# A change to a kernel

A Trainium2 kernel in Tile. Each change is traced through the code before it is run; then its result is given, and at the end why.

## The inputs

From the reference program:

~~~python
D_MODEL = 1024
BATCH = 1
SEQ = 256
DEPTH = 1
CHUNK = 64
N_META = 16
BLOCK = math.gcd(N_META, CHUNK)
N_MIXERS = 2
N_LAYERS_A = (DEPTH + N_MIXERS - 1) // N_MIXERS
N_LAYERS_B = DEPTH // N_MIXERS
EPS = 1e-6
D_FF = 2816
A_HEADS = 8
A_DK = D_MODEL // 2 // A_HEADS
A_DV = D_MODEL // A_HEADS
A_CONV = 4
A_QK = A_HEADS * A_DK
A_V = A_HEADS * A_DV
A_COLS = 2 * A_QK + 2 * A_V + 2 * A_HEADS
B_HEADS = 8
B_DK = 128
B_DV = D_MODEL // B_HEADS
B_F = B_HEADS * B_DK
B_I = B_HEADS * B_DV
B_COLS = 2 * B_F + 2 * B_I
DEPTH_2 = 2
N_A_LAYERS = DEPTH_2 // 2
N_B_LAYERS = DEPTH_2 - N_A_LAYERS
NEG_INF = -1e30
GDN_QK_HEADS = 8
GDN_V_HEADS = 16
GDN_HEAD_DIM = 128
GDN_QK_DIM = GDN_QK_HEADS * GDN_HEAD_DIM
GDN_V_DIM = GDN_V_HEADS * GDN_HEAD_DIM
GDN_CONV_DIM = 2 * GDN_QK_DIM + GDN_V_DIM
GDN_IN_DIM = GDN_CONV_DIM + GDN_V_DIM + 2 * GDN_V_HEADS
GDN_CONV_WIDTH = 4
GDN_CHUNK = 64
SWA_Q_HEADS = 16
SWA_KV_HEADS = 4
SWA_GROUP = SWA_Q_HEADS // SWA_KV_HEADS
SWA_WINDOW = 128
def setup_inputs(seed=0):
    out = dict(first_inputs(seed))
    for name, value in second_inputs(seed + 1).items():
        if name != "x":
            out[name + "_2"] = value
    return out
def setup_inputs(seed=0):
    import zlib
    import numpy as np
    out = dict(_drawn_inputs(seed))
    spreads = {}
    factors = {'a_conv_b': 3.451,
     'a_norm_w_2': 4.205,
     'a_out_norm_w_2': 6.774,
     'kv_norm_w_2': 8.0,
     'b_norm_w_2': 8.0,
     'b_sinks_2': 197.091,
     'ffn_norm_w_2': 4.184,
     'ffn_conv_b_2': 4.063,
     'final_norm_w_2': 22.533,
     'rel_bias_table_2': 3.201}
    for name, (base, spread) in spreads.items():
        noise = np.random.default_rng([zlib.crc32(name.encode()), seed]).standard_normal(out[name].shape)
        drawn = base * np.exp(spread * noise) if base else spread * noise
        out[name] = jnp.asarray(drawn.astype(out[name].dtype))
    for name, factor in factors.items():
        out[name] = (out[name] * factor).astype(out[name].dtype)
    return out
~~~

## The kernel

This version passes the check below. Parts that the changes do not touch are left out, as marked.

~~~python
import math
from contextlib import ExitStack, contextmanager
import numpy as np
import concourse.bass as bass
import concourse.tile as tile
from concourse import mybir
from concourse._compat import with_exitstack
F32 = mybir.dt.float32
F32R = mybir.dt.float32r
I32 = mybir.dt.int32
AF = mybir.ActivationFunctionType
ALU = mybir.AluOpType
# ... lines 13 to 16 left out
KD = 8
NM = 16
SEQ = 256
TT = NM + SEQ
# ... lines 21 to 25 left out
AC_B = AC_W + 32
GC_W = AC_B + 8
FC_W = GC_W + 128
FC_B = FC_W + 2 * 132
WO_C = FC_B + 88
NCOL = WO_C + 1
K_ID = 0
K_TRI = 128
K_ML = 256
K_GD = 512
# ... lines 36 to 41 stand in the diff
    V, S, P_, T_ = nc.vector, nc.scalar, nc.gpsimd, nc.tensor
    const = ctx.enter_context(tc.tile_pool(name="const", bufs=1))
    wraw = ctx.enter_context(tc.tile_pool(name="wraw", bufs=4))
    wspl = ctx.enter_context(tc.tile_pool(name="wspl", bufs=5))
    act_p = ctx.enter_context(tc.tile_pool(name="act", bufs=1))
    wk = ctx.enter_context(tc.tile_pool(name="wk", bufs=2))
    sm = ctx.enter_context(tc.tile_pool(name="sm", bufs=2))
    pp = ctx.enter_context(tc.tile_pool(name="pp", bufs=1, space=PSUM))
    rot = [0]
    def ps_mm(tag=None):
        if tag is None:
            rot[0] += 1
            tag = "st" if rot[0] % 3 == 0 else "mm"
        return pp.tile([128, 512], F32, name=tag, tag=tag, bufs=2 if tag == "st" else 4)
    def ps_ax():
        return pp.tile([128, 512], F32, name="ax", tag="ax", bufs=2)
    state = {"next": 0, "half": {}, "extra": None, "end": 0}
    NH = 2 * w.shape[0]
    def load_half(u, eng=None):
        raw = wraw.tile([128, 1024], F32, name="raw", tag="raw")
        (eng or nc.sync).dma_start(out=raw, in_=w[u // 2, :, (u % 2) * 1024:(u % 2) * 1024 + 1024])
        pool = wspl
        if state["extra"] is not None and u < state["end"] and u % 8 in (1, 4, 7):
            pool = state["extra"]
        hi = pool.tile([128, 1024], F32R, name="whi", tag="whi")
# ... lines 67 to 69 left out
        V.tensor_tensor(out=lo, in0=raw, in1=hi.bitcast(F32), op=ALU.subtract)
        state["half"][u] = (hi, lo)
    @contextmanager
    def more_weights(first, tiles):
        with tc.tile_pool(name="wx", bufs=3) as pool:
            state["extra"], state["end"] = pool, (first + tiles) // 8
            yield
            state["extra"] = None
    def ahead(hf):
        while state["next"] < NH and state["next"] <= hf:
            load_half(state["next"])
            state["next"] += 1
    def wtile(base, i):
        t = base + i
        hf = t // 8
        ahead(hf + 2)
        hi, lo = state["half"][hf]
        c = (t % 8) * 128
        return hi[:, c:c + 128], lo[:, c:c + 128]
    h = act_p.tile([128, KD, TT], F32, name="h")
    xh = act_p.tile([128, KD, TT], F32R, name="xh")
    xl = act_p.tile([128, KD, TT], F32R, name="xl")
# ... lines 92 to 98 left out
    ident = kct[:, K_ID:K_ID + 128]
# ... lines 100 to 107 left out
    S.activation(out=dm0, in_=epsc[:, 0:1], func=AF.Silu)
# ... lines 109 to 112 left out
    lastsilu = [None]
    def gcol(i, k):
        return colt[:, G_COL + i * 8 + k:G_COL + i * 8 + k + 1]
    def mm3(ps, wt, x, first, last):
        hi, lo = wt
        xhh, xll = x
        T_.matmul(ps, hi, xhh, start=first, stop=False)
        T_.matmul(ps, hi, xll, start=False, stop=False)
        T_.matmul(ps, lo, xhh, start=False, stop=last)
    def proj_m(base, m, kt, rhs, T, tag=None):
        ps = ps_mm(tag)[:, :T]
        for k in range(kt):
            mm3(ps, wtile(base, m * kt + k), rhs(k), k == 0, k == kt - 1)
        return ps
    def proj(base, nm, kt, rhs, T, evac, group=0):
        m = 0
        if group:
            pss = [ps_mm()[:, :T] for _ in range(group)]
            for k in range(kt):
                xhh, xll = rhs(k)
                wts = [wtile(base, j * kt + k) for j in range(group)]
                for j in range(group):
                    T_.matmul(pss[j], wts[j][0], xhh, start=(k == 0), stop=False)
                for j in range(group):
                    T_.matmul(pss[j], wts[j][1], xhh, start=False, stop=False)
                for j in range(group):
                    T_.matmul(pss[j], wts[j][0], xll, start=False, stop=(k == kt - 1))
            for j in range(group):
                evac(j, pss[j])
            m = group
        for m in range(m, nm):
            evac(m, proj_m(base, m, kt, rhs, T))
    def rsqrt_dve(v, n, pool):
        y = pool.tile([128, n], F32, name="rq_y")
        t = pool.tile([128, n], F32, name="rq_t")
        V.tensor_scalar(out=t.bitcast(I32), in0=v.bitcast(I32), scalar1=1, scalar2=None,
                        op0=ALU.logical_shift_right)
        V.tensor_scalar(out=y.bitcast(I32), in0=t.bitcast(I32), scalar1=-1, scalar2=0x5f3759df,
                        op0=ALU.mult, op1=ALU.add)
        for _ in range(3):
# ... lines 153 to 157 left out
    class Norm:
        def __init__(self, T):
            self.T = T
            self.acc = wk.tile([128, TT], F32, name="acc", tag="acc", bufs=2)
            self.n = 0
        def add(self, src, warm=True):
            a = self.acc[:, :self.T]
            if self.n == 0:
                S.activation(out=a, in_=src, func=AF.Square)
            else:
                sq = wk.tile([128, TT], F32, name="sq", tag="sq", bufs=3)
                S.activation(out=sq[:, :self.T], in_=src, func=AF.Square)
                if self.n < KD - 1:
                    V.tensor_tensor(out=a, in0=a, in1=sq[:, :self.T], op=ALU.add)
                else:
                    self.last = sq
            self.n += 1
            if self.n == 4 and warm:
                d = sm.tile([128, 1], F32, name="dmy", tag="dmy")
                S.activation(out=d, in_=a[:, 0:1], func=AF.Sqrt)
        def finish(self, half=False, act=True):
            T = self.T
            offs = (0, NM, NM + 128) if T == TT else (0, 128)
            n = len(offs)
            c = 4.0 if half else 1.0
            sd = sm.tile([128, 3], F32, name="sd", tag="sd")
            pa = ps_ax()
# ... lines 185 to 188 left out
            ps = ps_ax()
            for i, o in enumerate(offs):
                T_.matmul(ps[:, i:i + 1], self.last[:, o:o + 128], ones[:, 0:1], start=True, stop=True)
            V.scalar_tensor_tensor(out=sd[:, :n], in0=ps[:, :n], scalar=c / D, in1=sd[:, :n],
# ... lines 193 to 199 left out
            pb = ps_ax()
            for i, o in enumerate(offs):
                wd = NM if (T == TT and i == 0) else 128
                T_.matmul(pb[:, o:o + wd], rt[:, i:i + 1].to_broadcast([128, 128]), ident[:, :wd],
                          start=True, stop=True)
            rb = wk.tile([128, TT], F32, name="rb", tag="rb", bufs=2)
# ... lines 206 to 208 left out
    def prep(k, gi, t0):
        hk = h[:, k, t0:]
        S.activation(out=xh[:, k, t0:], in_=hk, func=AF.Identity, scale=gcol(gi, k))
        V.scalar_tensor_tensor(out=xl[:, k, t0:], in0=hk, scalar=gcol(gi, k),
                               in1=xh[:, k, t0:].bitcast(F32), op0=ALU.mult, op1=ALU.subtract)
    def prep_full(k, gi, t0, rb):
        hk = h[:, k, t0:]
        T = TT - t0
        xn = wk.tile([128, TT], F32, name="xn", tag="sq", bufs=3)
        V.scalar_tensor_tensor(out=xn[:, :T], in0=hk, scalar=gcol(gi, k), in1=rb[:, :T],
                               op0=ALU.mult, op1=ALU.mult)
        S.copy(xh[:, k, t0:], xn[:, :T])
        V.tensor_tensor(out=xl[:, k, t0:], in0=xn[:, :T], in1=xh[:, k, t0:].bitcast(F32), op=ALU.subtract)
    def xrhs(t0):
        return lambda k: (xh[:, k, t0:], xl[:, k, t0:])
    def split(dh, dl, src):
        S.copy(dh, src)
        V.tensor_tensor(out=dl, in0=src, in1=dh.bitcast(F32), op=ALU.subtract)
    def done(name):
        if dbg is not None and name in dbg:
            nc.sync.dma_start(out=dbg[name], in_=h)
        return stop == name
    def down(base, kt, rhs, T, t0, post, fin, group=0):
        if post is None:
            def evac(m, ps):
                V.tensor_tensor(out=h[:, m, t0:], in0=ps, in1=h[:, m, t0:], op=ALU.add)
                fin(m)
            proj(base, KD, kt, rhs, T, evac, group)
            return
        gi, half = post
        nrm = Norm(T)
        with tc.tile_pool(name="yg", bufs=1) as yp:
            yg = yp.tile([128, KD, TT], F32, name="yg")
            def evac(m, ps):
                nrm.add(ps)
                S.activation(out=yg[:, m, :T], in_=ps, func=AF.Identity, scale=gcol(gi, m))
            proj(base, KD, kt, rhs, T, evac, group)
            _, rb = nrm.finish(half)
            for m in range(KD):
                t = wk.tile([128, TT], F32, name="t1", tag="t1", bufs=2)
                V.tensor_tensor(out=t[:, :T], in0=yg[:, m, :T], in1=(nrm.pb if m < 2 else rb)[:, :T], op=ALU.mult)
                V.tensor_tensor(out=h[:, m, t0:], in0=h[:, m, t0:], in1=t[:, :T], op=ALU.add)
                fin(m)
    def ffn(base, T, t0, rb, conv, post, fin, group=4):
        with tc.tile_pool(name="hid", bufs=1) as hp, more_weights(base, 66 * KD):
# ... lines 254 to 278 left out
    base = 0
# ... lines 280 to 288 left out
    _, rb = n0.finish(act=False)
# ... lines 290 to 295 left out
    ffn(base, TT, 0, rb, None, (1, True), fin, group=0)
# ... lines 297 to 302 left out
        V.scalar_tensor_tensor(out=a, in0=x, scalar=-1.0, in1=x, op0=ALU.mult, op1=ALU.max)
# ... lines 304 to 307 left out
        V.tensor_scalar(out=a, in0=e, scalar1=2.0, scalar2=None, op0=ALU.add)
        V.reciprocal(a, a)
        y = pool.tile([128, n], F32, name="lg_y")
        V.tensor_tensor(out=y, in0=e, in1=a, op=ALU.mult)
        V.tensor_tensor(out=a, in0=y, in1=y, op=ALU.mult)
        V.tensor_scalar(out=e, in0=a, scalar1=1.0 / 17.0, scalar2=None, op0=ALU.mult)
        for d in (15, 13, 11, 9, 7, 5, 3):
            V.scalar_tensor_tensor(out=e, in0=e, scalar=1.0 / d, in1=a, op0=ALU.add, op1=ALU.mult)
        V.scalar_tensor_tensor(out=e, in0=e, scalar=1.0, in1=y, op0=ALU.add, op1=ALU.mult)
# ... lines 317 to 323 left out
    with tc.tile_pool(name="ml", bufs=1) as mp, tc.tile_pool(name="mw", bufs=2) as mq, more_weights(base, 32 * KD):
# ... lines 325 to 334 left out
        def ev_qk(m, ps):
            c = (4, 5, 6, 7, 0, 1, 2, 3)[m]
            zr = wk.tile([128, TT], F32, name="zr", tag="fu0", bufs=2)
            V.tensor_tensor(out=zr, in0=ps, in1=rb, op=ALU.mult)
            wc = lambda tap: colt[:, AC_W + tap * 8 + c:AC_W + tap * 8 + c + 1]
            y = wk.tile([128, TT], F32, name="cy", tag="fu1", bufs=2)
            S.activation(out=y, in_=zr, func=AF.Identity, scale=wc(3), bias=colt[:, AC_B + c:AC_B + c + 1])
            for d in (1, 2, 3):
                V.scalar_tensor_tensor(out=y[:, d:], in0=zr[:, :TT - d], scalar=wc(3 - d), in1=y[:, d:],
                                       op0=ALU.mult, op1=ALU.add)
            lastsilu[0] = S.activation(out=qk[:, c, :], in_=y, func=AF.Silu)
        def ev_v(m, ps):
            vr = wk.tile([128, TT], F32, name="vr", tag="fu0", bufs=2)
            V.tensor_tensor(out=vr, in0=ps, in1=rb, op=ALU.mult)
            pt = ps_ax()
            T_.transpose(pt[:, 0:128], vr[:, NM:NM + 128], ident)
            T_.transpose(pt[:, 128:256], vr[:, NM + 128:], ident)
            T_.transpose(pt[:16, 256:384], vr[:, 0:NM], ident)
            S.copy(va[:, 1:3, m, 0:128], pt[:, 0:256].rearrange("p (a b) -> p a b", a=2))
            S.copy(va[:16, 0, m, 0:128], pt[:16, 256:384])
        proj(base, 4, KD, xrhs(0), TT, ev_v, group=4)
        def vp(m):
            ev_v(m, proj_m(base, vpos[m], KD, xrhs(0), TT))
        def kqp(m):
            ev_qk(m, proj_m(base, kqpos[m], KD, xrhs(0), TT))
# ... lines 360 to 363 left out
        psg = ps_ax()
        for k in range(KD):
            mm3(psg[:16, :TT], (gwh[:, k, :], gwl[:, k, :]), (xh[:, k, :], xl[:, k, :]), k == 0, k == KD - 1)
        gr = mp.tile([16, TT], F32, name="gr")
        V.tensor_tensor(out=gr, in0=psg[:16, :TT], in1=rb[:16, :], op=ALU.mult)
        kqp(0)
        vp(4)
        pgt = ps_ax()
        for i, (o, n) in enumerate(((0, 128), (NM, 128), (NM + 128, 128))):
            T_.transpose(pgt[:, i * 16:i * 16 + 16], gr[:, o:o + n], ident[:16, :16])
        V.tensor_tensor(out=g_sb, in0=pgt[:, 0:48].rearrange("p (a b) -> p a b", a=3),
                        in1=rowt[:, 0:16].unsqueeze(1).to_broadcast([128, 3, 16]), op=ALU.add)
# ... lines 376 to 380 left out
        V.tensor_scalar(out=fx, in0=fx, scalar1=0.0, scalar2=None, op0=ALU.min)
        V.scalar_tensor_tensor(out=lff, in0=lg, scalar=-2.0, in1=fx, op0=ALU.mult, op1=ALU.add)
        kqp(1)
        vp(5)
        psf = ps_ax()
# ... lines 386 to 394 left out
        V.scalar_tensor_tensor(out=G_[:16, 0, :], in0=psf[:16, 0:8], scalar=-1.0, in1=g_sb[:16, 0, 0:8],
                               op0=ALU.mult, op1=ALU.add)
        V.scalar_tensor_tensor(out=G_[:, 1:3, :], in0=psf[:, 8:24].rearrange("p (a b) -> p a b", a=2), scalar=-1.0,
                               in1=g_sb[:, 1:3, 0:8], op0=ALU.mult, op1=ALU.add)
        kqp(2)
        vp(6)
        pst = ps_ax()
        T_.transpose(pst[:8, 0:16], G_[:16, 0, :], ident[:16, :16])
        T_.transpose(pst[:8, 16:144], G_[:, 1, :], ident)
        T_.transpose(pst[:8, 144:272], G_[:, 2, :], ident)
        gt = mp.tile([8, TT], F32, name="gt")
        V.tensor_copy(gt, pst[:8, :TT])
        mt = mp.tile([8, TT], F32, name="mt")
        V.tensor_tensor_scan(out=mt, data0=gt, data1=gt, initial=0.0, op0=ALU.max, op1=ALU.max)
        kqp(3)
        vp(7)
        psm = ps_ax()
        for i in range(2):
            T_.transpose(psm[:, i * 8:i * 8 + 8], mt[:, NM + i * 128:NM + i * 128 + 128], ident[:8, :8])
# ... lines 414 to 416 left out
        def exp_after(ins):
            after(lastsilu[0], ins)
        def sc(hd):
# ... lines 420 to 422 left out
            pa = ps_ax()
            for i in range(2):
                T_.matmul(pa[:, i * 128:i * 128 + 128], M_[:, i, hd:hd + 1].to_broadcast([128, 128]), ident,
                          start=True, stop=True)
            T_.matmul(pa[:16, 256:512], kh[:, 0:NM], qh[:, NM:], start=True, stop=True)
# ... lines 428 to 432 left out
            exp_after(S.activation(out=wx, in_=wx, func=AF.Exp, scale=-1.0))
            wm = mq.tile([16, 256], F32, name="wm", tag="wm", bufs=3)
            exp_after(S.activation(out=wm, in_=pa[:16, 0:256], func=AF.Exp, scale=-1.0, bias=G_[:16, 0, hd:hd + 1]))
            pq = ps_mm()
            T_.matmul(pq[:, 0:256], kh[:, NM:NM + 128], qh[:, NM:], start=True, stop=True)
            T_.matmul(pq[:, 256:384], kh[:, NM + 128:], qh[:, NM + 128:], start=True, stop=True)
            V.scalar_tensor_tensor(out=wm, in0=pa[:16, 256:512], scalar=0.125, in1=wm, op0=ALU.mult, op1=ALU.mult)
            V.scalar_tensor_tensor(out=wx, in0=pq[:, 0:384], scalar=0.125, in1=wx, op0=ALU.mult, op1=ALU.mult)
            wms[hd], wxs[hd] = wm, wx
        def num(hd):
            wm, wx = wms.pop(hd), wxs.pop(hd)
            pn = ps_mm()
# ... lines 445 to 456 left out
            for i in range(2):
                S.activation(out=hb[:, i, :], in_=pnv[:, i, 0:128], func=AF.Copy, scale=dn[:, i:i + 1])
            pns[hd] = hb
        def fin_head(hd):
            hb = pns.pop(hd)
            pt = ps_ax()
            for i in range(2):
                T_.transpose(pt[:, i * 128:i * 128 + 128], hb[:, i, :], ident)
            y = mq.tile([128, 256], F32, name="my", tag="my")
            V.scalar_tensor_tensor(out=y, in0=ogs.pop(hd), scalar=1.0, in1=pt[:, 0:256], op0=ALU.add, op1=ALU.mult)
            split(hh[:, hd, :], hl[:, hd, :], y)
        def ogp(m):
            ps = proj_m(base, ogpos[m], KD, xrhs(NM), SEQ)
            t = wk.tile([128, TT], F32, name="ot", tag="fu0", bufs=2)
            V.tensor_tensor(out=t[:, :SEQ], in0=ps, in1=rb[:, NM:], op=ALU.mult)
            og = mq.tile([128, SEQ], F32, name="og", tag="og", bufs=6)
            S.activation(out=og, in_=t[:, :SEQ], func=AF.Tanh, scale=0.5)
# ... lines 474 to 478 left out
        V.tensor_tensor(out=em, in0=F_, in1=M_, op=ALU.add)
        exp_after(S.activation(out=em, in_=em, func=AF.Exp, scale=-1.0))
        V.tensor_scalar(out=em, in0=em, scalar1=2.0, scalar2=None, op0=ALU.mult)
# ... lines 482 to 493 left out
        down(base, 8, lambda k: (hh[:, k, :], hl[:, k, :]), SEQ, NM, (3, False), fin, group=4)
        base += 8 * KD
    if done("ml"):
        return
    _, rb = n2.finish()
    n3 = Norm(SEQ)
    ffn(base, SEQ, NM, rb, None, (5, True), lambda m: n3.add(h[:, m, NM:]))
    base += 66 * KD
    if done("ffn2"):
        return
    rt, rb = n3.finish()
    for k in range(KD):
        prep_full(k, 6, NM, rb)
    n4 = Norm(SEQ)
# ... lines 508 to 516 stand in the diff
        bah, bal = unit_r(), unit_r()
        split(bah, bal, bat)
        bah = bah.rearrange("p (a b) -> p a b", a=KD)
        bal = bal.rearrange("p (a b) -> p a b", a=KD)
        ud = [gdr.tile([128, 16, 128], F32, name=f"ud{i}") for i in range(2)]
        xd = [gdr.tile([128, 16, 128], F32, name=f"xd{i}") for i in range(2)]
# ... lines 523 to 533 stand in the diff
            wc = lambda tap: colt[:, GC_W + tap * 32 + c:GC_W + tap * 32 + c + 1]
            y = wk.tile([128, TT], F32, name="gy", tag="fu0", bufs=2)[:, :SEQ]
            S.activation(out=y, in_=ps, func=AF.Copy, scale=wc(3))
            for d in (1, 2, 3):
                V.scalar_tensor_tensor(out=y[:, d:], in0=ps[:, :SEQ - d], scalar=wc(3 - d), in1=y[:, d:],
                                       op0=ALU.mult, op1=ALU.add)
            return y
        def ev_qk(m, ps):
            y = conv4((m + 8) % 16, ps)
            dst = unit()
            (kT if m < 8 else qT)[m % 8] = dst
            lastsilu[0] = S.activation(out=dst, in_=y, func=AF.Silu)
            sq = wk.tile([128, TT], F32, name="sq", tag="sq", bufs=3)
            S.activation(out=sq[:, :SEQ], in_=dst, func=AF.Square)
            for i in range(2):
                T_.matmul(pss[:, i * 16 + m:i * 16 + m + 1], sq[:, i * 128:i * 128 + 128], ones[:, 0:1],
                          start=True, stop=True)
        proj(base, 16, KD, xrhs(NM), SEQ, ev_qk, group=4)
        psb = ps_ax()
        for k in range(KD):
            mm3(psb[:32, :SEQ], (bah[:, k, :], bal[:, k, :]), (xh[:, k, NM:], xl[:, k, NM:]), k == 0, k == KD - 1)
        bar = gp.tile([32, SEQ], F32, name="bar")
        S.copy(bar, psb[:32, :SEQ])
        pbt = ps_ax()
        for i in range(2):
            T_.transpose(pbt[:, i * 32:i * 32 + 32], bar[:, i * 128:i * 128 + 128], ident[:32, :32])
        bab = gp.tile([128, 2, 32], F32, name="bab")
        V.tensor_copy(bab, pbt[:, 0:64].rearrange("p (a b) -> p a b", a=2))
        ssk = gp.tile([128, 2, 8], F32, name="ssk")
        nq2 = gp.tile([128, 2, 8], F32, name="nq2")
        psv = pss[:, 0:32].rearrange("p (a b) -> p a b", a=2)
        V.tensor_scalar(out=ssk, in0=psv[:, :, 0:8], scalar1=EPS, scalar2=None, op0=ALU.add)
        V.tensor_scalar(out=nq2, in0=psv[:, :, 8:16], scalar1=EPS, scalar2=4.0 * 128.0 * EPS,
                        op0=ALU.add, op1=ALU.mult)
# ... lines 568 to 587 stand in the diff
        V.tensor_tensor(out=ax_, in0=bab[:, :, 16:32],
                        in1=rowt[:, 16:32].unsqueeze(1).to_broadcast([128, 2, 16]), op=ALU.add)
        axf = ax_.rearrange("p a b -> p (a b)")
        lg = lnsig(axf, 32, gp, lastsilu[0])
        V.tensor_scalar(out=axf, in0=axf, scalar1=0.0, scalar2=None, op0=ALU.max)
        V.scalar_tensor_tensor(out=axf, in0=lg, scalar=2.0, in1=axf, op0=ALU.mult, op1=ALU.add)
        ea = gp.tile([128, 16], F32, name="ea")
        ex(out=ea, in_=rowt[:, 32:48], func=AF.Exp)
        gg = gp.tile([128, 2, 16], F32, name="gg")
        V.scalar_tensor_tensor(out=gg, in0=ax_, scalar=-1.0, in1=ea.unsqueeze(1).to_broadcast([128, 2, 16]),
                               op0=ALU.mult, op1=ALU.mult)
        bt = gp.tile([128, 2, 16], F32, name="bt")
        ex(out=bt, in_=bab[:, :, 0:16], func=AF.Exp, scale=-1.0)
        btf = bt.rearrange("p a b -> p (a b)")
        V.tensor_scalar(out=btf, in0=btf, scalar1=1.0, scalar2=None, op0=ALU.add)
        V.reciprocal(btf, btf)
        cc = gp.tile([128, 2, 16], F32, name="cc")
        for i in range(2):
            V.tensor_tensor(out=cc[:, i, :].rearrange("p (a b) -> p a b", b=2),
                            in0=bt[:, i, :].rearrange("p (a b) -> p a b", b=2),
                            in1=rk2[:, i, :].unsqueeze(2).to_broadcast([128, 8, 2]), op=ALU.mult)
        cn = gp.tile([128, 2, 16], F32, name="cn")
        V.tensor_scalar(out=cn, in0=cc, scalar1=-1.0, scalar2=None, op0=ALU.mult)
        pgc = ps_ax()
        for i in range(2):
            T_.matmul(pgc[:, i * 16:i * 16 + 16], tri, gg[:, i, :], start=True, stop=True)
        T_.matmul(pgc[:, 32:48], ones, gg[:, 0, :], start=True, stop=True)
        gc = gp.tile([128, 2, 16], F32, name="gc")
        V.tensor_copy(gc, pgc[:, 0:32].rearrange("p (a b) -> p a b", a=2))
        gx = gp.tile([128, 16], F32, name="gx")
        V.tensor_tensor(out=gx, in0=pgc[:, 32:48], in1=gc[:, 0, :], op=ALU.subtract)
        U, N21, A, Vp, zs, hhs, hls = {}, {}, {}, {}, {}, {}, {}
        SU = 16 * 128
# ... lines 621 to 637 stand in the diff
                for i in range(2):
                    T_.matmul(pg[:, i * 128:i * 128 + 128], gc[:, i, vh:vh + 1].to_broadcast([128, 128]), ident,
                              start=True, stop=True)
                dc = gq.tile([128, 384], F32, name="dc", tag="dc", bufs=2)
                for i in range(2):
                    V.scalar_tensor_tensor(out=dc[:, i * 256:i * 256 + 128], in0=pg[:, i * 128:i * 128 + 128],
                                           scalar=gc[:, i, vh:vh + 1], in1=gd_mask, op0=ALU.subtract, op1=ALU.min)
                ex(out=dc[:, 128:256], in_=pg[:, 128:256], func=AF.Exp, bias=gx[:, vh:vh + 1])
# ... lines 646 to 684 stand in the diff
                def pv(t):
# ... lines 686 to 696 stand in the diff
                if n < 64:
                    for g in range(4):
                        T_.matmul(px[:, 256 + g * 64:256 + g * 64 + 64], Y[:, g, :], half(R, g, 0),
# ... lines 700 to 708 stand in the diff
                vh = 2 * q8 + j
# ... lines 710 to 737 stand in the diff
            rv = sm.tile([128, 4], F32, name="rv", tag="rv")
            V.scalar_tensor_tensor(out=rv.rearrange("p (j i) -> p j i", j=2),
                                   in0=ss.rearrange("p (j i) -> p j i", j=2), scalar=4.0 / 128.0,
                                   in1=nq2[:, :, q8].unsqueeze(1).to_broadcast([128, 2, 2]),
                                   op0=ALU.mult, op1=ALU.add)
# ... lines 743 to 781 stand in the diff
    for k in range(KD):
        prep_full(k, 9, NM, rb)
    n5 = Norm(SEQ)
    def fin(m):
        prep(m, 7, NM)
        n5.add(h[:, m, NM:])
    ffn(base, SEQ, NM, None, 0, None, fin)
    base += 66 * KD
    if done("ffn3"):
        return
    rt, rb = n5.finish()
    n6 = Norm(SEQ)
    with more_weights(base, 20 * KD), tc.tile_pool(name="at", bufs=1) as ap_, tc.tile_pool(name="aw", bufs=2) as aq, \
            tc.tile_pool(name="dr", bufs=1, space=DRAM) as dr:
# ... lines 796 to 802 left out
        pb = ps_ax()
        T_.matmul(pb[:16, 0:384], relt, kbt[:32, :], start=True, stop=True)
        bv = ap_.tile([16, 384], F32, name="bv")
        V.tensor_tensor(out=bv, in0=pb[:16, 0:384], in1=msk, op=ALU.add)
        dv_ = dr.tile([128, 16, 384], F32, name="dv_")
        nc.gpsimd.dma_start(out=dv_.rearrange("q h x -> h q x"),
                            in_=bv.unsqueeze(1).to_broadcast([16, 128, 384]))
# ... lines 810 to 813 left out
        vt = ap_.tile([128, 2, 256], F32, name="vt")
        hh = ap_.tile([128, 8, SEQ], F32R, name="ahh")
        hl = ap_.tile([128, 8, SEQ], F32R, name="ahl")
        def ev_kv(m, ps):
            if m < 2:
                V.tensor_tensor(out=kk[:, m, :], in0=ps, in1=rb[:, :SEQ], op=ALU.mult)
            else:
                t = wk.tile([128, TT], F32, name="vtt", tag="fu0")[:, :SEQ]
                S.copy(t, ps)
                pt = ps_ax()
                for i in range(2):
                    T_.transpose(pt[:, i * 128:i * 128 + 128], t[:, i * 128:i * 128 + 128], ident)
                for i in range(2):
                    S.activation(out=vt[:, i, (m - 2) * 128:(m - 2) * 128 + 128], in_=pt[:, i * 128:i * 128 + 128],
                                 func=AF.Copy, scale=rt[:, i:i + 1])
        proj(base, 4, KD, xrhs(NM), SEQ, ev_kv, group=4)
        base += 4 * KD
        for k in range(KD):
            prep(k, 8, NM)
        qts, pts = {}, {}
        def qp(m):
            ps = proj_m(base, m, KD, xrhs(NM), SEQ)
            qt = aq.tile([128, SEQ], F32, name="qt", tag="qt", bufs=2)
            V.tensor_tensor(out=qt, in0=ps, in1=rb[:, :SEQ], op=ALU.mult)
            qts[m] = qt
        def hq_of(m, hf):
            return (m if m < 4 else m + 4) + 4 * hf
        def sco(m):
            qt = qts.pop(m)
# ... lines 843 to 845 left out
            for hf in range(2):
                hq = h0 + 4 * hf
                p0 = 64 * hf
                kh = kk[p0:p0 + 64, hq // 8, :]
                qh = qt[p0:p0 + 64, :]
                ps_ = ps_mm()
# ... lines 852 to 858 left out
                V.reduce_max(out=mx[:, hf, 0:1], in_=s[:, 0:128], axis=AX.X)
                V.reduce_max(out=mx[:, hf, 1:2], in_=s[:, 128:384], axis=AX.X)
                ss.append(s)
# ... lines 862 to 864 left out
            for hf in range(2):
                hq = h0 + 4 * hf
                sk = rowt[:, 48 + hq:49 + hq]
                s = ss[hf]
                V.tensor_scalar(out=nm[:, hf, :], in0=mx[:, hf, :], scalar1=sk, scalar2=-1.0,
                                op0=ALU.max, op1=ALU.mult)
                S.activation(out=s[:, 0:128], in_=s[:, 0:128], func=AF.Exp, bias=nm[:, hf, 0:1],
                             accum_out=dn[:, hf, 0:1])
                S.activation(out=s[:, 128:384], in_=s[:, 128:384], func=AF.Exp, bias=nm[:, hf, 1:2],
                             accum_out=dn[:, hf, 1:2])
                S.activation(out=es[:, hf, :], in_=nm[:, hf, :], func=AF.Exp, bias=sk)
# ... lines 876 to 878 left out
        def pv(m):
            ss, dn = pts.pop(m)
            pTs = []
            for hf in range(2):
                pt = ps_ax()
                for i in range(3):
                    T_.transpose(pt[:, i * 128:i * 128 + 128], ss[hf][:, i * 128:i * 128 + 128], ident)
                pT = aq.tile([128, 384], F32, name="pT", tag="pT", bufs=3)
                S.copy(pT, pt[:, 0:384])
                pTs.append(pT)
            po = ps_mm()
            for hf in range(2):
                kv = hq_of(m, hf) // 4
                v0 = vt[:, 0, kv * 64:kv * 64 + 64]
                v1 = vt[:, 1, kv * 64:kv * 64 + 64]
                pT = pTs[hf]
                o0 = hf * 64
                T_.matmul(po[:, o0:o0 + 64], pT[:, 0:128], v0, start=True, stop=True)
                T_.matmul(po[:, 128 + o0:128 + o0 + 64], pT[:, 128:256], v0, start=True, stop=False)
                T_.matmul(po[:, 128 + o0:128 + o0 + 64], pT[:, 256:384], v1, start=False, stop=True)
            on = aq.tile([128, 256], F32, name="on", tag="on", bufs=2)
            V.tensor_tensor(out=on.rearrange("p (n f d) -> p n f d", n=2, f=2),
                            in0=po[:, 0:256].rearrange("p (n f d) -> p n f d", n=2, f=2),
                            in1=dn.rearrange("p f n -> p n f").unsqueeze(3).to_broadcast([128, 2, 2, 64]),
                            op=ALU.mult)
            px = ps_ax()
            for i in range(2):
                T_.transpose(px[:, i * 128:i * 128 + 128], on[:, i * 128:i * 128 + 128], ident)
# ... lines 907 to 918 left out
        down(base, 8, lambda k: (hh[:, k, :], hl[:, k, :]), SEQ, NM, None, lambda m: n6.add(h[:, m, NM:]), group=4)
        base += 8 * KD
    if done("attn"):
        return
    _, rb = n6.finish()
    for k in range(KD):
        prep_full(k, 10, NM, rb)
    n7 = Norm(SEQ)
    ffn(base, SEQ, NM, None, 1, None, lambda m: n7.add(h[:, m, NM:]))
    base += 66 * KD
    if done("ffn4"):
        return
    _, rb = n7.finish()
    for k in range(KD):
        o = wk.tile([128, TT], F32, name="o", tag="sq", bufs=3)[:, :SEQ]
        V.scalar_tensor_tensor(out=o, in0=h[:, k, NM:], scalar=gcol(11, k), in1=rb[:, :SEQ],
# ... lines 935 to 945 left out
def layout(inputs):
    f = lambda n: np.asarray(inputs[n])
    x, meta = f("x"), f("meta_tokens")
    xt = np.concatenate([meta, x[0]], 0).T.reshape(8, 128, TT).transpose(1, 0, 2)
    ff = [m for j in range(KF) for m in (j, KF + j)]
    d8 = list(range(8))
# ... lines 952 to 983 left out
    gw = ai[:, 3072:].reshape(8, 128, 16).transpose(1, 0, 2)
# ... lines 985 to 1019 left out
~~~

## The check

Each version is built for the chip and then run in the instruction-level simulator with its race detector on. The run must end, and the outputs must be finite and agree with the reference within bounds. A version can fail by a data race, a semaphore race, a deadlock, NaN or inf, wrong values, a read of memory that it has not written, or a refusal by the build. The simulator fills memory that was never written with NaN and refuses most reads of bytes that still belong to an earlier tile. Tile gives a tile its slot at its first write; tiles of one tag take their slots in the order in which the code first writes them, while other ready work may be reordered; a deadlock over slots is found when the kernel is built.

## Change 1, to the kernel above

~~~diff
--- before.py
+++ after.py
@@ -36,6 +36,54 @@
 K_LV = 640
 LEVELS = (16, 32, 64)
 NKC = K_LV + 64 * len(LEVELS)
+class Weave:
+    def __init__(self, pe):
+        self.pe, self.now = pe, 0.0
+        self.done, self.fillers, self.chains, self.active, self.delayed = set(), [], [], [], []
+    def later(self, gen, lat):
+        self.delayed.append([self.now + lat, gen])
+    def step(self):
+        while self.fillers:
+            try:
+                r = next(self.fillers[0])
+            except StopIteration:
+                self.fillers.pop(0)
+                return True
+            if r is None:
+                self.now += self.pe
+                return True
+            return False
+        return False
+    def advance(self, c, pool):
+        try:
+            cost, lat = next(c[1])
+            self.now += cost
+            c[0] = self.now + lat
+        except StopIteration:
+            pool.remove(c)
+    def need(self, name):
+        while name not in self.done:
+            ready = [c for c in self.delayed if c[0] <= self.now]
+            if ready:
+                self.advance(ready[0], self.delayed)
+            elif not self.step():
+                self.now = min(c[0] for c in self.delayed)
+    def run(self, conc):
+        while self.chains or self.active or self.delayed or self.fillers:
+            for c in list(self.chains):
+                if len(self.active) < conc and all(d in self.done for d in c[0]):
+                    self.active.append([self.now, c[1]])
+                    self.chains.remove(c)
+            pick = None
+            for pool in (self.delayed, self.active):
+                for c in pool:
+                    if pick is None and c[0] <= self.now:
+                        pick = (c, pool)
+            if pick is not None:
+                self.advance(*pick)
+            elif not self.step():
+                wait = [c[0] for c in self.delayed + self.active]
+                self.now = min(wait) if wait else self.now
 @with_exitstack
 def stack_kernel(ctx, tc, w, xt, cols, rows, gw, baw, rel, kc, kb, out, dbg=None, stop=None):
     nc = tc.nc
@@ -508,9 +556,9 @@
     with tc.tile_pool(name="gd", bufs=1) as gp, tc.tile_pool(name="gw", bufs=2) as gq, \
             tc.tile_pool(name="gdr", bufs=1, space=DRAM) as gdr:
         def unit():
-            return gp.tile([128, SEQ], F32, name="u1k", tag="u1k", bufs=32)
+            return gp.tile([128, SEQ], F32, name="u1k", tag="u1k", bufs=50)
         def unit_r():
-            return gp.tile([128, SEQ], F32R, name="u1k", tag="u1k", bufs=32)
+            return gp.tile([128, SEQ], F32R, name="u1k", tag="u1k", bufs=50)
         Vn = gp.tile([128, 2, 16, 128], F32, name="Vn")
         bat = unit()
         nc.gpsimd.dma_start(out=bat, in_=baw.rearrange("p a b -> p (a b)"))
@@ -523,11 +571,12 @@
         yd = [gdr.tile([128, 16, 128], F32, name=f"yd{i}") for i in range(2)]
         rbuf = {}
         for n in LEVELS:
-            rbuf[n] = gp.tile([128, 4, 128], F32, name=f"R{n}")
-            P_.memset(rbuf[n], 0.0)
+            rbuf[n] = [gp.tile([128, 4, 128], F32, name=f"R{n}_{i}") for i in range(2)]
+            for r in rbuf[n]:
+                P_.memset(r, 0.0)
         for t in xd + yd:
-            for i in range(4):
-                nc.gpsimd.dma_start(out=t[:, 4 * i:4 * i + 4, :], in_=rbuf[16])
+            nc.gpsimd.dma_start(out=t.rearrange("p (a b) c -> p a (b c)", a=4),
+                                in_=rbuf[16][0].rearrange("p b c -> p (b c)").unsqueeze(1).to_broadcast([128, 4, 512]))
         pss = ps_mm("mm")
         qT, kT = {}, {}
         def conv4(c, ps):
@@ -568,20 +617,10 @@
         sskf = ssk.rearrange("p a b -> p (a b)")
         rk = rsqrt_dve(sskf, 16, gp)
         nk = gp.tile([128, 2, 8], F32, name="nk")
-        V.tensor_tensor(out=nk.rearrange("p a b -> p (a b)"), in0=sskf, in1=rk, op=ALU.mult)
+        V.scalar_tensor_tensor(out=nk.rearrange("p a b -> p (a b)"), in0=sskf, scalar=0.5, in1=rk,
+                               op0=ALU.mult, op1=ALU.mult)
         rk2 = gp.tile([128, 2, 8], F32, name="rk2")
         V.reciprocal(rk2.rearrange("p a b -> p (a b)"), sskf)
-        def vp(m):
-            y = conv4(16 + m, proj_m(base + 128, m, KD, xrhs(NM), SEQ))
-            lastsilu[0] = S.activation(out=y, in_=y, func=AF.Silu)
-            pt = ps_ax()
-            for i in range(2):
-                T_.transpose(pt[:, i * 128:i * 128 + 128], y[:, i * 128:i * 128 + 128], ident)
-            for i in range(2):
-                S.activation(out=Vn[:, i, m, :], in_=pt[:, i * 128:i * 128 + 128], func=AF.Copy,
-                             scale=nk[:, i, m // 2:m // 2 + 1])
-        for m in range(16):
-            vp(m)
         def ex(*args, **kw):
             after(lastsilu[0], S.activation(*args, **kw))
         ax_ = gp.tile([128, 2, 16], F32, name="ax_")
@@ -621,17 +660,46 @@
         def diag(t):
             return [bass.AP(tensor=t.tensor, offset=t.offset + (16 * SU + 16) * a,
                             ap=[[128, 16], [SU, 16], [1, 16]]) for a in range(8)]
+        fill = Weave(pe=0.32)
+        def vp(m):
+            ps = ps_mm("st")[:, :SEQ]
+            for k in range(KD):
+                mm3(ps, wtile(base + 128, m * KD + k), xrhs(NM)(k), k == 0, k == KD - 1)
+                yield
+            y = conv4(16 + m, ps)
+            t = wk.tile([128, TT], F32, name="vs", tag="fu1", bufs=2)[:, :SEQ]
+            S.activation(out=t, in_=y, func=AF.Tanh, scale=0.5)
+            V.scalar_tensor_tensor(out=y, in0=t, scalar=1.0, in1=y, op0=ALU.add, op1=ALU.mult)
+            fill.later(vt(m, y), 3.5)
+        def vt(m, y):
+            pt = ps_ax()
+            for i in range(2):
+                T_.transpose(pt[:, i * 128:i * 128 + 128], y[:, i * 128:i * 128 + 128], ident)
+            for i in range(2):
+                S.activation(out=Vn[:, i, m, :], in_=pt[:, i * 128:i * 128 + 128], func=AF.Copy,
+                             scale=nk[:, i, m // 2:m // 2 + 1])
+            fill.done.add(("v", m))
+            yield 0.43, 0.0
+        def zp(m):
+            ps = ps_mm("st")[:, :SEQ]
+            for k in range(KD):
+                mm3(ps, wtile(base + 256, m * KD + k), xrhs(NM)(k), k == 0, k == KD - 1)
+                yield
+            t = wk.tile([128, TT], F32, name="zt", tag="fu1", bufs=2)[:, :SEQ]
+            S.activation(out=t, in_=ps, func=AF.Tanh, scale=0.5)
+            z = unit()
+            V.scalar_tensor_tensor(out=z, in0=t, scalar=1.0, in1=ps, op0=ALU.add, op1=ALU.mult)
+            zs[m] = z
+            fill.done.add(("z", m))
         def stage1(q8):
             kt, qt = kT.pop(q8), qT.pop(q8)
-            pk = ps_mm("st")
+            pk = ps_mm("mm")
             T_.matmul(pk[:, 0:256], kt[:, 0:128], kt, start=True, stop=True)
             T_.matmul(pk[:, 256:384], kt[:, 128:256], kt[:, 128:256], start=True, stop=True)
-            pq = ps_mm("st")
+            pq = ps_mm("mm")
             T_.matmul(pq[:, 0:256], kt[:, 0:128], qt, start=True, stop=True)
             T_.matmul(pq[:, 256:384], kt[:, 128:256], qt[:, 128:256], start=True, stop=True)
-            u = gq.tile([128, 4, 128], F32, name="U", tag="U", bufs=4)
-            n21 = gq.tile([128, 2, 128], F32, name="N21", tag="N21", bufs=4)
-            aa = gq.tile([128, 2, 384], F32, name="A", tag="A", bufs=4)
+            U[q8], A[q8], N21[q8] = [unit(), unit()], [unit(), unit(), unit()], unit()
             for j in range(2):
                 vh = 2 * q8 + j
                 pg = ps_ax()
@@ -646,39 +714,52 @@
                 dv = dc.rearrange("p (a b) -> p a b", a=3)[:, 0:3:2, :]
                 ex(out=dv, in_=dv, func=AF.Exp)
                 for i in range(2):
-                    V.scalar_tensor_tensor(out=u[:, 2 * j + i, :], in0=pk[:, i * 256:i * 256 + 128],
+                    V.scalar_tensor_tensor(out=U[q8][j][:, i * 128:i * 128 + 128], in0=pk[:, i * 256:i * 256 + 128],
                                            scalar=cn[:, i, vh:vh + 1], in1=dc[:, i * 256:i * 256 + 128],
                                            op0=ALU.mult, op1=ALU.mult)
-                V.tensor_tensor(out=n21[:, j, :], in0=pk[:, 128:256], in1=dc[:, 128:256], op=ALU.mult)
-                V.tensor_tensor(out=aa[:, j, :], in0=pq[:, 0:384], in1=dc, op=ALU.mult)
-            U[q8], N21[q8], A[q8] = u, n21, aa
-            nc.gpsimd.dma_start(out=ud[q8 // 4][:, 4 * (q8 % 4):4 * (q8 % 4) + 4, :], in_=u)
+                c0 = 4 * (q8 % 4) + 2 * j
+                nc.sync.dma_start(out=ud[q8 // 4][:, c0:c0 + 2, :], in_=U[q8][j])
+                V.tensor_tensor(out=N21[q8][:, j * 128:j * 128 + 128], in0=pk[:, 128:256], in1=dc[:, 128:256],
+                                op=ALU.mult)
+                V.tensor_tensor(out=A[q8][j], in0=pq[:, 0:256], in1=dc[:, 0:256], op=ALU.mult)
+                V.tensor_tensor(out=A[q8][2][:, j * 128:j * 128 + 128], in0=pq[:, 256:384], in1=dc[:, 256:384],
+                                op=ALU.mult)
+                yield 1.06, 0.8
+        def front(hf):
+            for q8 in range(4 * hf, 4 * hf + 4):
+                yield from stage1(q8)
+            fill.done.add(("s", hf))
         def invert(hf):
-            B = gp.tile([128, 16, 16], F32, name="B")
+            B = gp.tile([128, 16, 16], F32, name="B", tag="B", bufs=1)
             for a, src in enumerate(diag(ud[hf])):
-                (nc.gpsimd if a % 2 else nc.scalar).dma_start(out=B[16 * a:16 * a + 16], in_=src)
-            X = gp.tile([128, 16, 16], F32, name="Xs")
-            Y = gp.tile([128, 16, 16], F32, name="Ys")
+                (nc.gpsimd if a % 2 else nc.sync).dma_start(out=B[16 * a:16 * a + 16], in_=src)
+            X = gp.tile([128, 16, 16], F32, name="Xs", tag="Xs", bufs=1)
+            Y = gp.tile([128, 16, 16], F32, name="Ys", tag="Ys", bufs=1)
             P_.memset(X, 0.0)
             P_.memset(X.rearrange("p a b -> p (a b)")[:, 0:256:17], 1.0)
+            yield 0.0, 9.0
             for i in range(1, 16):
                 t = gp.tile([128, 15, 15], F32, name="tmp", tag="tmp", bufs=1)
                 V.tensor_tensor(out=t[:, 0:i, 0:i], in0=X[:, 0:i, 0:i].rearrange("p k j -> p j k"),
                                 in1=B[:, 0:i, i].unsqueeze(1).to_broadcast([128, i, i]), op=ALU.mult)
                 V.reduce_sum(out=X[:, i, 0:i], in_=t[:, 0:i, 0:i], axis=AX.X)
+                yield 0.0, 0.6
             S.copy(Y, X.rearrange("p i j -> p j i"))
             for a, (dx, dy) in enumerate(zip(diag(xd[hf]), diag(yd[hf]))):
                 nc.gpsimd.dma_start(out=dx, in_=X[16 * a:16 * a + 16])
-                nc.scalar.dma_start(out=dy, in_=Y[16 * a:16 * a + 16])
+                nc.sync.dma_start(out=dy, in_=Y[16 * a:16 * a + 16])
+            yield 0.0, 6.0
+            fill.done.add(("i", hf))
         def levels(q8):
             u = U.pop(q8)
             X = gq.tile([128, 4, 128], F32, name="X", tag="X", bufs=2)
             Y = gq.tile([128, 4, 128], F32, name="Y", tag="Y", bufs=2)
             g0 = 4 * (q8 % 4)
-            nc.gpsimd.dma_start(out=X, in_=xd[q8 // 4][:, g0:g0 + 4, :])
-            nc.gpsimd.dma_start(out=Y, in_=yd[q8 // 4][:, g0:g0 + 4, :])
+            nc.sync.dma_start(out=X, in_=xd[q8 // 4][:, g0:g0 + 4, :])
+            nc.sync.dma_start(out=Y, in_=yd[q8 // 4][:, g0:g0 + 4, :])
+            yield 0.0, 3.0
             for li, n in enumerate(LEVELS):
-                R = rbuf[n]
+                R = rbuf[n][q8 % 2]
                 def half(t, g, two):
                     v = t.rearrange("p g (b two n) -> p g b two n", two=2, n=n)
                     return v[:, :, :, two, :] if g is None else v[:, g, :, two, :]
@@ -686,11 +767,13 @@
                     return t.rearrange("p (g b n) -> p g b n", g=4, n=n)
                 pr = ps_mm("mm")
                 for g in range(4):
-                    T_.matmul(pr[:, g * 64:g * 64 + 64], u[:, g, :], half(X, g, 0), start=True, stop=True)
+                    T_.matmul(pr[:, g * 64:g * 64 + 64], u[g // 2][:, (g % 2) * 128:(g % 2) * 128 + 128],
+                              half(X, g, 0), start=True, stop=True)
                 mask = kct[:, K_LV + li * 64:K_LV + li * 64 + 64]
                 V.tensor_tensor(out=half(R, None, 0), in0=pv(pr[:, 0:256]),
                                 in1=mask.rearrange("p (b n) -> p b n", n=n).unsqueeze(1).to_broadcast(
                                     [128, 4, 64 // n, n]), op=ALU.mult)
+                yield 0.43, 1.0
                 px = ps_mm("mm")
                 for g in range(4):
                     T_.matmul(px[:, g * 64:g * 64 + 64], R[:, g, :], half(Y, g, 1), start=True, stop=True)
@@ -700,9 +783,12 @@
                                   start=True, stop=True)
                     V.tensor_tensor(out=half(X, None, 0), in0=half(X, None, 0), in1=pv(px[:, 256:512]), op=ALU.add)
                 V.tensor_tensor(out=half(Y, None, 1), in0=half(Y, None, 1), in1=pv(px[:, 0:256]), op=ALU.add)
-            return Y
+                yield (0.86, 1.3) if n < 64 else (0.43, 1.0)
+            yield from solve(q8, Y)
         def solve(q8, Y):
             n21 = N21.pop(q8)
+            fill.need(("v", 2 * q8))
+            fill.need(("v", 2 * q8 + 1))
             pc = gq.tile([128, 4, 128], F32, name="pc", tag="pc", bufs=2)
             pw = ps_mm("mm")
             for j in range(2):
@@ -710,28 +796,33 @@
                 T_.matmul(pw[:, j * 128:j * 128 + 128], Y[:, 2 * j, :], Vn[:, 0, vh, :], start=True, stop=True)
                 S.activation(out=pc[:, 2 * j, :], in_=pw[:, j * 128:j * 128 + 128], func=AF.Copy,
                              scale=cc[:, 0, vh:vh + 1])
+            yield 0.43, 1.0
             pw2 = ps_mm("mm")
             for j in range(2):
-                T_.matmul(pw2[:, j * 128:j * 128 + 128], n21[:, j, :], pc[:, 2 * j, :], start=True, stop=True)
+                T_.matmul(pw2[:, j * 128:j * 128 + 128], n21[:, j * 128:j * 128 + 128], pc[:, 2 * j, :],
+                          start=True, stop=True)
             V.tensor_tensor(out=Vn[:, 1, 2 * q8:2 * q8 + 2, :], in0=Vn[:, 1, 2 * q8:2 * q8 + 2, :],
                             in1=pw2[:, 0:256].rearrange("p (a b) -> p a b", a=2), op=ALU.subtract)
+            yield 0.43, 1.0
             pw3 = ps_mm("mm")
             for j in range(2):
                 vh = 2 * q8 + j
                 T_.matmul(pw3[:, j * 128:j * 128 + 128], Y[:, 2 * j + 1, :], Vn[:, 1, vh, :], start=True, stop=True)
                 S.activation(out=pc[:, 2 * j + 1, :], in_=pw3[:, j * 128:j * 128 + 128], func=AF.Copy,
                              scale=cc[:, 1, vh:vh + 1])
-            return pc
+            yield 0.43, 1.0
+            yield from outp(q8, pc)
         def outp(q8, pc):
             aa = A.pop(q8)
             po = ps_mm("mm")
             ss = sm.tile([128, 4], F32, name="ss", tag="ss")
             for j in range(2):
                 o0 = j * 256
-                T_.matmul(po[:, o0:o0 + 128], aa[:, j, 0:128], pc[:, 2 * j, :], start=True, stop=True)
-                T_.matmul(po[:, o0 + 128:o0 + 256], aa[:, j, 128:256], pc[:, 2 * j, :], start=True, stop=False)
-                T_.matmul(po[:, o0 + 128:o0 + 256], aa[:, j, 256:384], pc[:, 2 * j + 1, :], start=False, stop=True)
-            ob = gq.tile([128, 4, 128], F32, name="ob", tag="ob", bufs=1)
+                T_.matmul(po[:, o0:o0 + 128], aa[j][:, 0:128], pc[:, 2 * j, :], start=True, stop=True)
+                T_.matmul(po[:, o0 + 128:o0 + 256], aa[j][:, 128:256], pc[:, 2 * j, :], start=True, stop=False)
+                T_.matmul(po[:, o0 + 128:o0 + 256], aa[2][:, j * 128:j * 128 + 128], pc[:, 2 * j + 1, :],
+                          start=False, stop=True)
+            ob = gq.tile([128, 4, 128], F32, name="ob", tag="ob", bufs=2)
             for g in range(4):
                 S.activation(out=ob[:, g, :], in_=po[:, g * 128:g * 128 + 128], func=AF.Square,
                              accum_out=ss[:, g:g + 1])
@@ -743,39 +834,44 @@
             ro = rsqrt_dve(rv, 4, sm)
             for g in range(4):
                 S.activation(out=ob[:, g, :], in_=po[:, g * 128:g * 128 + 128], func=AF.Copy, scale=ro[:, g:g + 1])
+            yield 1.28, 4.5
             pt = ps_mm("mm")
             for g in range(4):
                 T_.transpose(pt[:, g * 128:g * 128 + 128], ob[:, g, :], ident)
             for j in range(2):
                 vh = 2 * q8 + j
+                fill.need(("z", vh))
                 y = gq.tile([128, 256], F32, name="gyo", tag="gyo", bufs=1)
                 V.scalar_tensor_tensor(out=y, in0=pt[:, j * 256:j * 256 + 256], scalar=colt[:, WO_C:WO_C + 1],
                                        in1=zs.pop(vh), op0=ALU.mult, op1=ALU.mult)
                 hhs[vh], hls[vh] = unit_r(), unit_r()
                 split(hhs[vh], hls[vh], y)
-        def zp(m):
-            ps = proj_m(base + 256, m, KD, xrhs(NM), SEQ, "mm")
-            t = wk.tile([128, TT], F32, name="zt", tag="fu1", bufs=2)[:, :SEQ]
-            S.activation(out=t, in_=ps, func=AF.Tanh, scale=0.5)
-            z = unit()
-            V.scalar_tensor_tensor(out=z, in0=t, scalar=1.0, in1=ps, op0=ALU.add, op1=ALU.mult)
-            zs[m] = z
-        for q8 in range(4):
-            stage1(q8)
-        invert(0)
-        for m in range(4):
-            zp(m)
-        for q8 in range(4, 8):
-            stage1(q8)
-        invert(1)
-        for q8 in range(8):
-            Y = levels(q8)
-            for m in range(4 + 2 * q8, min(16, 6 + 2 * q8)):
-                zp(m)
-            outp(q8, solve(q8, Y))
-        base += 48 * KD
-        down(base, 16, lambda k: (hhs[k], hls[k]), SEQ, NM, None, lambda m: n4.add(h[:, m, NM:]), group=2)
-        base += 16 * KD
+            yield 0.85, 1.5
+            fill.done.add(("h", q8))
+        base_o = base + 48 * KD
+        def op_first():
+            pss = [ps_mm("st")[:, :SEQ] for _ in range(2)]
+            for k in range(16):
+                while ("h", k // 2) not in fill.done:
+                    yield ("h", k // 2)
+                for j in range(2):
+                    mm3(pss[j], wtile(base_o, j * 16 + k), (hhs[k], hls[k]), k == 0, k == 15)
+                    yield
+            for j in range(2):
+                ev_o(j, pss[j])
+        def ev_o(m, ps):
+            V.tensor_tensor(out=h[:, m, NM:], in0=ps, in1=h[:, m, NM:], op=ALU.add)
+            n4.add(h[:, m, NM:])
+        fill.fillers = [vp(m) for m in range(16)] + [zp(m) for m in range(16)] + [op_first()]
+        for _ in range(3 * KD):
+            fill.step()
+        fill.chains = [([], front(0)), ([("s", 0)], invert(0)), ([("s", 0)], front(1)),
+                       ([("s", 1), ("i", 0)], invert(1))]
+        fill.chains += [([("i", q8 // 4)] + ([("h", q8 - 2)] if q8 > 1 else []), levels(q8)) for q8 in range(8)]
+        fill.run(3)
+        for m in range(2, KD):
+            ev_o(m, proj_m(base_o, m, 16, lambda k: (hhs[k], hls[k]), SEQ))
+        base += 64 * KD
     if done("gdn"):
         return
     _, rb = n4.finish()
~~~

### Trace

1. Hunks in order.
- `Weave`: trace-time Python generator scheduler with its own clock `now`; touches no memory.
- `unit`/`unit_r`: tag `u1k` goes from 32 to 50 slots of 1 KiB.
- `rbuf[n]`: two tiles per level. `xd`/`yd` are zeroed by one broadcast DMA each.
- `nk` gains a factor 0.5; the old `vp` loop is removed.
- New generators `vp`, `vt`, `zp`: PSUM tags `st` and `ax`, SBUF tags `fu0` and `fu1`.
- `stage1`: PSUM tag `mm`; U, A and N21 come from `unit()`; `ud` is written per j on sync.
- `invert`, `levels`, `solve` and `outp` become generators, with `ob` at 2 bufs.
- `op_first`, `ev_o` and `fill.run(3)` replace `down(..., group=2)`.

2. Are the zeros complete? `rbuf[16][0]` is [128,4,128], flattened to 512, broadcast to [128,4,512]. The target view `p a (b c)` is also [128,4,512]. A repeated source is allowed. `for r in rbuf[n]: P_.memset(r, 0.0)` covers both copies, so the half of R that levels never write stays zero in each.

3. Values of V. `y=(tanh(y/2)+1)*y` is 2·silu(y); `nk` is now 0.5·ssk·rk, so Vn is unchanged. `nk` has no other printed reader and is written before any `vt`. In `zp` only `in1=ps` is in PSUM, so one PSUM tensor input. Tanh operands are ordinary.

4. Can `fu0` (2 bufs) jam, since y is held until the delayed `vt`? One vp takes 8 yields of 0.32 = 2.56 plus a StopIteration step. The initial 24 steps cover vp(0) with 9, vp(1) with 9 and 6 of vp(2): two y tiles live, now = 22·0.32 = 7.04. vt(0) is due at 6.06, and `run` visits `delayed` first, so vt(0) is emitted before y(2). In general vt(m) is due 3.5 after y(m) and y(m+2) comes at least 5.12 after; both `run` and `need` serve due delayed work before `step`. Two slots suffice.

5. Can the trace loop stick? `need(("v",m))` has fillers or a delayed `vt`. `need(("z",m))` has zp ahead of `op_first`, so `min` of an empty list is not reached. `op_first` yields a tuple while `("h", k // 2)` is missing; `step` then returns False and `run` moves the clock to the next chain. Generators called through `need` are fillers or `vt`, never the running chain, so there is no re-entry.

6. `u1k` liveness against 50. After `ev_qk` 16 are live (bat, bah, bal end by psb). Each stage1 adds 6 and ends 2: for q8=0, 22 with kt/qt; for q8=3, 32 afterwards; for q8=7, 42+2+6 = 50 at most, then 48. Is a z made before that? front(0) runs from 7 to about 25, front(1) to about 43; fillers reach about 70 yields, while z(0) needs 136. None.

7. Next stretch. invert(0) starts near 25, waits 9, then 15 steps, then 6: `("i",0)` near 53. levels(0) and levels(1) start with 48 live. Their U pairs end about 12 later, near 65; z(0) comes no earlier than 136·0.32+16·0.43+17 ≈ 67, z(1) about 3 later, z(2) later still. The count falls by 4 with U, 2 with N21, 6 with A. After k heads it is 48−2k plus outstanding z. Each pair of heads spends about 25 with about 13 idle, giving about five z against four consumed. At k=2, about 44 plus a few, with U of heads 2 and 3 ending midway. The last head ends at 32. The bound holds, though tightly.

8. `X`, `Y`, `pc`, `ob` with 2 bufs: levels(q8) requires `("h", q8 - 2)`, so each parity is serial and at most two heads are open. `rbuf[n][q8 % 2]` follows the same parity. `gyo` with 1 buf is allocated after `need` and consumed before the next. `B`, `Xs`, `Ys` with 1 buf: invert(1) waits for `("i", 0)`.

9. PSUM: `st` 2, `mm` 4, `ax` 2 = 8 banks. stage1 holds pk and pq across a yield; the level segments use and drain theirs within a segment, except `pt` held over `need("z")`. Three in `mm` at worst. Fillers hold one `st` at a time; `op_first` takes two after zp(15). Interleaved accumulation groups sit in separate banks, so no first matmul clears another's bits.

10. Weights. `wtile` is sequential through vp and zp. `op_first` at k=0, j=1 uses half 2 and loads through half 4: halves 0..4 are five `wspl` slots. At k=8, j=1 half 5 is loaded; half 0 was last read at k=7. It closes. `base_o` = base+384, and `base += 64 * KD` equals 384+128. Row order j·16+k and m·16+k agree.

11. Index changes: `u[g // 2][:, (g % 2) * 128...]` is old `u[:, 2j+i]`; `aa[2][:, j*128..]` holds pq 256:384 times dc 256:384. Both match their writers. ud pieces `c0 = 4*(q8%4)+2j` cover 0..15 in pairs. xd is read by levels after `("i", hf)`, and the tracked DRAM tile orders the DMAs.

12. Is `dma_start(out=ud[..][:, c0:c0+2, :], in_=U[q8][j])` legal? Out is [128,2,128], in is [128,256]: equal element counts and equal order, different ranks. The Trainium skill does not say whether a builder check refuses it; as a transfer it is well formed. This stays an open risk.

13. Space: +18 (u1k), +6 (R), +2 (ob), −24 (U, N21, A) = +2 KiB. An estimate of the visible pools: weights 56, act 25.5, const about 6.5, wk about 14, gd about 85, gw 20, near 207 of 208 KiB. Lines of const and of the norms are left out, so the exact sum cannot be formed. Another open risk.

14. Later name reuse: `vt = ap_.tile(...)` rebinds `vt` only after `fill.run`. `base` changes only after all generators finish. `ev_o` runs m=0,1 in `op_first`, then 2..7, so n4 counts eight adds in order.

15. Weighing: no race, value fault or stuck slot was found. What remains is the build: space near the limit and the rank mismatch of step 12. The riskiest new access is the 50-slot `u1k` rotation, closed by the count 42+2+6 and by z tiles coming after `("i", 0)`. The forecast is a pass.

Verdict before the run: it passes the check (chance of passing: 72 in 100).

### Result

The version passed the check.

## Why change 1 passed

A near version deadlocked:

~~~text
DeadlockException: Deadlock detected!
Tile Y_9207 (needed by I-9209, InstDMACopy from kernel.py::758) is waiting for a slot of tag 'Y' (without tag= or offset=, a tile's tag is its name) of pool 'gw' (bufs=2); all of that tag's slots are held by Y_8820, Y_9172.
Tile X_9513 (needed by I-9515, InstDMACopy from kernel.py::757) is waiting for a slot of tag 'X' (without tag= or offset=, a tile's tag is its name) of pool 'gw' (bufs=2); all of that tag's slots are held by X_9171, X_9206.
[cut]
~~~

From that version to this one (the hunks that bear on the fault; 5 others are left out):

~~~diff
--- before.py
+++ after.py
@@ -72,5 +72,5 @@
         while self.chains or self.active or self.delayed or self.fillers:
             for c in list(self.chains):
-                if len(self.active) < conc and (c[0] is None or c[0] in self.done):
+                if len(self.active) < conc and all(d in self.done for d in c[0]):
                     self.active.append([self.now, c[1]])
                     self.chains.remove(c)
@@ -865,6 +866,7 @@
         for _ in range(3 * KD):
             fill.step()
-        fill.chains = [(None, front(0)), (("s", 0), invert(0)), (("s", 0), front(1)), (("s", 1), invert(1))]
-        fill.chains += [(("i", q8 // 4), levels(q8)) for q8 in range(8)]
+        fill.chains = [([], front(0)), ([("s", 0)], invert(0)), ([("s", 0)], front(1)),
+                       ([("s", 1), ("i", 0)], invert(1))]
+        fill.chains += [([("i", q8 // 4)] + ([("h", q8 - 2)] if q8 > 1 else []), levels(q8)) for q8 in range(8)]
         fill.run(3)
         for m in range(2, KD):
~~~

Most fragile are `X` and `Y`, with `bufs=2`, against `fill.run(3)`, which allows three open chains. Each head writes both at the start of `levels`, but last reads `Y` in `solve`, at `Y[:, 2 * j + 1, :]`; `X` is last written at level 32 and last read by the first matmuls of level 64.

The near version gated a head only on `("i", q8 // 4)`, so a third head could be emitted while two were open. The message shows this: X_9206 had obtained a slot, but its partner Y_9207 waited behind Y_8820 and Y_9172; then X_9513, of a fourth head, waited behind X_9171 and X_9206. The rest of the cycle is cut.

This version adds `("h", q8 - 2)` to each head's conditions, and `all(d in self.done for d in c[0])` enforces it. `("h", q8)` is added after the head's last segment is emitted, so at most one head per parity is open, and every reader of the slot's old tile precedes the new write in the code. The deciding rule comes from the code's buffer counts and the message; Tile refuses the cycle while building.

On a chip. No chip run of this version is shown, and a pass in the simulator leaves that open.

The trace in hindsight. The forecast was right. Step 8 decided it: each parity is serial, "at most two heads are open", matching two slots of `X`, `Y`, `pc` and `ob`. Recounted: 42+2+6 = 50 units at the last `stage1`, 136 yields before z(0), and 18+6+2−24 = +2 KiB all hold. Step 7's z timing is an estimate, and step 13 rested on left-out lines. The pass settles that the build accepts the ranks of step 12, that the pools fit, and that 50 `u1k` slots bring no deadlock. Step 15 named `u1k` as riskiest; the near run shows that `X` and `Y` were at least as exposed.

To carry over. When sequential per-head code becomes interleaved generators, compare the number that may be open at once with the `bufs` of every tag held across a yield, and find the condition that keeps the first at or below the second.
